# A change to a kernel

A Trainium2 kernel in Tile. Each change is traced through the code before it is run; then its result is given, and at the end why.

## The inputs

From the reference program:

~~~python
D_MODEL = 2048
BATCH = 1
SEQ = 256
DEPTH = 2
DEC_BATCH = 8
DEC_SEQ = 4
PAST_LEN = 2048
PAGE_SIZE = 128
S5_WIDTH = D_MODEL // 2
CONV_WIDTH = D_MODEL - S5_WIDTH
S5_GROUP_CH = 16
S5_GROUPS = S5_WIDTH // S5_GROUP_CH
S5_STATE = 64
IN_COLS = S5_WIDTH + 2 * CONV_WIDTH
CONV_K = 31
D_FF = (11 * D_MODEL) // 4
FFN_K = 3
PE_DIM = 256
LN_EPS = 1e-5
DT_MIN = 1e-3
DT_MAX = 1e-1
ALPHA = (2.0 * DEPTH) ** 0.25
BETA = (8.0 * DEPTH) ** -0.25
kernel_name = "hymba_s5_conformer_convffn_deepnorm_step"
~~~

The reference program's inputs, by name, type and shape:

~~~text
x_prompt: float32 [1, 256, 2048]
x_sample: float32 [8, 4, 2048]
state_s5_re: float32 [2, 8, 64, 64]
state_s5_im: float32 [2, 8, 64, 64]
cache_conv: float32 [2, 8, 30, 1024]
cache_ffn_conv: float32 [2, 8, 2, 11264]
p_prompt: float32 [2, 1, 256, 256]
p_sample: float32 [2, 8, 4, 256]
w_in: float32 [2, 2048, 3072]
s5_lam_re: float32 [2, 64, 64]
s5_lam_im: float32 [2, 64, 64]
s5_log_dt: float32 [2, 64]
s5_b_re: float32 [2, 64, 64, 16]
s5_b_im: float32 [2, 64, 64, 16]
s5_c_re: float32 [2, 64, 16, 64]
s5_c_im: float32 [2, 64, 16, 64]
s5_d: float32 [2, 64, 16]
s5_w_glu: float32 [2, 1024, 1024]
conv_w: float32 [2, 31, 1024]
conv_b: float32 [2, 1024]
conv_ln_g: float32 [2, 1024]
conv_ln_b: float32 [2, 1024]
w_out: float32 [2, 2048, 2048]
ln1_g: float32 [2, 2048]
ln1_b: float32 [2, 2048]
ffn_w_up: float32 [2, 2048, 11264]
ffn_conv_w: float32 [2, 3, 11264]
ffn_conv_b: float32 [2, 11264]
ffn_w_down: float32 [2, 5632, 2048]
ln2_g: float32 [2, 2048]
ln2_b: float32 [2, 2048]
pe_w: float32 [2, 256, 2048]
pe_w_gate: float32 [2, 2048, 2048]
ln3_g: float32 [2, 2048]
ln3_b: float32 [2, 2048]
~~~

## The kernel

This version passes the check below. Parts that the changes do not touch are left out, as marked.

~~~python
from contextlib import ExitStack
import concourse.bass as bass
import concourse.tile as tile
from concourse import mybir
from concourse.masks import make_identity
F32 = mybir.dt.float32
F32R = mybir.dt.float32r
I32 = mybir.dt.int32
AF = mybir.ActivationFunctionType
OP = mybir.AluOpType
P = 128
DM = 2048
KD = DM // P
SEQ = 256
NB = 8
NT = 4
TOK = SEQ + NB * NT
DEPTH = 2
# ... lines 19 to 23 left out
CVC = 8
# ... lines 25 to 30 left out
CW = 30 + SEQ + 1
CS = CK - 1 + NT + 1
CBW = CW + NB * CS
STW = CBW - 3
EW = 2 + SEQ + NB * 6
TG = TOK // 3
STEP = 4
NCH = TOK // STEP
UB = 8
SB = 8
SPLIT_AHEAD = 2
RAW_BUFS = 4
SUB_BUFS = 5
LO_BUFS = 4
RATE = (1.05, 0.9)
SETUP_RATE = 3
BANK = 1400.0
TICK = 2
U_LAG = 8000.0
BACK_LAG = 7000.0
LOAD_LAG = 8000.0
PS_LAG = 1500.0
PJ_LAG = 6000.0
Q_LAG = 3000.0
W1 = 8
MEAN = 4
B_LAG = 6000.0
M0_LAG = 8000.0
# ... lines 59 to 64 stand in the diff
NATIVE = 10
G_CUT = (32, 40, 64, 64)
U_AT = {1: [4], 2: [5], 3: [6], 4: [7]}
PRM = {}
_o = 0
for _n, _w in (("ln1_g", 16), ("ln1_b", 16), ("ln2_g", 16), ("ln2_b", 16),
               ("conv_b", 8), ("conv_ln_g", 8), ("conv_ln_b", 8), ("s5_d", 8),
               ("ffn_conv_w0", 88), ("ffn_conv_w1", 88), ("ffn_conv_w2", 88), ("ffn_conv_b", 88)):
    PRM[_n] = _o
    _o += _w
NPRM = _o
NMIX = PRM["ffn_conv_w0"]
EPARTS = ((0, 1), (2, 3, 4, 5), (6, 7), (8, 9), (10, 11, 12, 13), (14, 15))
def _order(mat, ms, ks, g):
    ms, ks = list(ms), list(ks)
    out = [(mat, k, m) for k in ks for m in ms[:g]]
    for m in ms[g:]:
        out += [(mat, k, m) for k in ks]
    return out
def layer_phases():
    ph = [("u0", _order("w_in", range(4), range(KD), 4))]
    for j in range(CVC):
        ph.append((f"p{j}", _order("w_in", [8 + j, 16 + j], range(KD), 0)))
        if j in U_AT:
            ph.append((f"v{j}", _order("w_in", U_AT[j], range(KD), 0)))
    ph.append(("g", _order("s5_w_glu", range(8), range(8), 4)))
    ph.append(("o", _order("w_out", range(KD), range(KD), 5)))
    for z, ms in enumerate(EPARTS[:3]):
        ph.append((f"e{z}", _order("pe_w", ms, range(PEK), 0)))
    j0 = 0
    for h, n in enumerate(FH):
        ms = [m for j in range(j0, j0 + n) for m in (j, FF + j)]
        ph.append((f"up{h}", _order("ffn_w_up", ms, range(KD), 5 if h == 0 else 0)))
# ... lines 98 to 101 left out
        ph.append((f"dn{h}", dn))
        j0 += n
    for z, ms in enumerate(EPARTS[3:]):
        ph.append((f"e{3 + z}", _order("pe_w", ms, range(PEK), 0)))
    ph.append(("pg", _order("pe_w_gate", range(KD), range(KD), 5)))
    return ph
PHASES = layer_phases()
NBLK = sum(len(b) for _, b in PHASES)
NUNIT = NBLK // UB
assert NUNIT * UB == NBLK
class Meter:
    def __init__(self, core, eng):
        self.core, self.eng = core, eng
    def __getattr__(self, name):
        f = getattr(self.eng, name)
        def call(out, *args, **kw):
# ... lines 118 to 122 left out
            self.core.dve_c = max(self.core.dve_c, self.core.pe_t) + cost
# ... lines 124 to 129 left out
        return self.t[ix[1]]
class Core:
    def __init__(self, tc, a, ctx):
        self.tc, self.nc, self.a, self.ctx = tc, tc.nc, a, ctx
        self.V = Meter(self, tc.nc.vector)
        self.pe_t = self.pe_l = self.dve_t = self.dve_c = 0.0
        self.freed = []
        self.scan = None
        self.rate = SETUP_RATE
        self.bg = []
        self.late, self.timed = [], []
        self.evq, self.ev_pos, self.acc_n = [], 0, 0
        self.lz, self.lz_n = None, 0
        self.pos = 0
        self.next_dma = 0
        self.next_hi = 0
        self.next_lo = 0
        self.raw = {}
# ... lines 148 to 153 stand in the diff
            u = self.next_dma
            t = self.wp.tile([P, UB * P], F32, tag="wraw", name="wraw", bufs=RAW_BUFS)
            self.nc.sync.dma_start(t, self.a["wts"][u])
            self.raw[u] = t
            self.next_dma += 1
    def stream_hi(self, upto):
        upto = min(upto, self.nblk // SB - 1)
        while self.next_hi <= upto:
            s = self.next_hi
            if s < NATIVE:
                self.stream_dma(s)
                self.sub[s] = [self.raw.pop(s)]
                self.next_hi += 1
                self.stream_dma(s + RAW_BUFS - 1)
                continue
            self.stream_dma(s + 1)
            hi = self.wp.tile([P, SB * P], F32R, tag="whi", name="whi", bufs=SUB_BUFS)
            self.nc.scalar.activation(hi, self.raw[s], AF.Copy)
            self.sub[s] = [hi]
            self.next_hi += 1
    def stream_lo(self, upto):
        upto = min(upto, self.nblk // SB - 1)
        while self.next_lo <= upto:
# ... lines 177 to 182 left out
            self.V.tensor_tensor(lo, self.raw.pop(s), self.sub[s][0].bitcast(F32), OP.subtract)
            self.sub[s].append(lo)
            self.next_lo += 1
            self.freed.append((s + RAW_BUFS, self.dve_c + FREE_LAG))
    def next_block(self):
        s, o = divmod(self.pos, SB)
        if o == 0:
# ... lines 190 to 193 left out
            self.sub.pop(s - 1, None)
        if o % TICK == 0:
            if s < NATIVE:
                self.need(2 * s + o // 4)
            self.tick()
        self.pos += 1
        return [w[:, o * P:(o + 1) * P] for w in self.sub[s]]
    def start(self, gen, rate):
        b = [gen, rate, 0.0]
        self.bg.append(b)
        return b
    def defer(self, n, fn):
        self.late.append([n, fn])
    def at(self, ns, fn):
        self.timed.append((self.pe_t + ns, fn))
    def run_timed(self, force=False):
        for x in list(self.timed):
# ... lines 211 to 216 stand in the diff
    def tick(self):
        for x in self.late:
            x[0] -= 1
        while self.late and self.late[0][0] <= 0:
            self.late.pop(0)[1]()
        while self.freed and self.freed[0][1] <= self.pe_t:
            self.stream_dma(self.freed.pop(0)[0])
        self.run_timed()
        if self.scan:
            self.scan[2] = min(self.scan[2] + self.rate * (self.pe_t - self.pe_l), BANK)
            while self.scan and self.scan[2] > 0 and self.step(self.scan):
                pass
        self.pe_l = self.pe_t
        for b in list(self.bg):
            if b is self.scan:
                continue
            b[2] = min(b[2] + b[1], 2 * b[1])
            while b[2] > 0 and self.step(b):
                pass
    def step(self, b):
        t = self.dve_t
        try:
            cost = next(b[0])
        except StopIteration:
            if b in self.bg:
                self.bg.remove(b)
            if b is self.scan:
                self.scan = None
            return False
        if cost is None:
            return False
        b[2] -= self.dve_t - t if b is self.scan else cost
        return True
    def finish(self, b):
        while b in self.bg:
            self.step(b)
            self.run_timed(True)
    def among(self, gens):
        while gens:
# ... lines 256 to 276 left out
    def need(self, k):
        while self.lz is not None and self.lz_n <= k + LOOK:
# ... lines 279 to 283 left out
    def acc_tile(self):
        while self.evq and self.evq[0][0] <= self.acc_n - 5:
            self.evict()
        self.acc_n += 1
        return self.ps.tile([P, 512], F32, tag="acc", name="acc", bufs=5)
    def evict(self):
        self.evq.pop(0)[1]()
# ... lines 291 to 296 left out
    def run(self, blocks, xs, evac, sums=None, wide=False):
# ... lines 298 to 300 left out
        for _, k, m in blocks:
# ... lines 302 to 306 left out
            if m not in accs:
                if wide and len(accs) == 4:
                    accs[m] = (1 << 30, self.ps.tile([P, 512], F32, tag="one", name="acc5", bufs=1))
                else:
                    t = self.acc_tile()
                    accs[m] = (self.acc_n, t)
            out = accs[m][1][:, :TOK]
            n = seen[m]
            first, last = n == 0, n == tot[m] - 1
            if len(w) == 1:
                self.pe_t += 485.0
                nc.tensor.matmul(out, w[0], self.x32[k], start=first, stop=last)
            else:
                xh, xl = xs(k)
                self.pe_t += 400.0
                nc.tensor.matmul(out, w[0], xh, start=first, stop=False)
                if k == k0 and not last and (pend or not seen[m]):
                    nc.tensor.matmul(out, w[1], xh, start=False, stop=False)
                    pend.append((out, w[0], xl))
                else:
                    nc.tensor.matmul(out, w[0], xl, start=False, stop=False)
                    nc.tensor.matmul(out, w[1], xh, start=False, stop=last)
            seen[m] += 1
            if last:
                a, t = accs.pop(m)
# ... lines 332 to 337 stand in the diff
        for b in range(4):
            c = slice(32 * b, 32 * b + 32)
            self.nc.tensor.matmul(out[c], w[:, c], x, start=start, stop=stop, tile_position=(0, 32 * b))
    def ln_begin(self, n):
        return {"n": n, "i": 0}
    def ln_tile(self, tag, bufs=1):
        return self.lp.tile([P, TOK], F32, tag=tag, name=tag, bufs=bufs)
    def ln_banks(self, st, n):
        if st["n"] != DM:
            return [self.acc_tile() for _ in range(n)]
        t = self.ps.tile([P, 2, 512], F32, tag="two", name="lnp", bufs=1)
        return [t[:, i] for i in range(n)]
    def ln_acc(self, st, v, last=False):
        nc = self.nc
        i = st["i"]
        st["i"] += 1
        if i == 0:
            def mean():
                cps = self.ln_banks(st, 1)[0]
                nc.tensor.matmul(cps[:, :TOK], self.ones_d, v, start=True, stop=True)
                st["c"], st["s1"], st["s2"] = self.ln_tile("ln_c"), self.ln_tile("ln_s1"), self.ln_tile("ln_s2")
                nc.scalar.activation(st["c"], cps[:, :TOK], AF.Copy, scale=float(DM) / P)
                st["v0"] = v
            def first():
                self.V.tensor_tensor(v, v, st["c"], OP.subtract)
                nc.scalar.activation(st["s2"], v, AF.Square)
            self.defer(st.get("mean", 2) if st["n"] == DM else MEAN, mean)
            self.defer(2, first)
            return
        def shift():
            if not (last and st.get("pre")):
                self.V.tensor_tensor(v, v, st["c"], OP.subtract)
            st["q"] = self.ln_tile("ln_q", 1)
            nc.scalar.activation(st["q"], v, AF.Square)
        def add():
            if last:
                st["tail"] = (v, st["q"])
                return
            self.V.tensor_tensor(st["s1"], st["v0"] if i == 1 else st["s1"], v, OP.add)
            self.V.tensor_tensor(st["s2"], st["s2"], st["q"], OP.add)
        self.defer(1, shift)
        self.defer(2, add)
    def ln_pre(self, st, v, scale=1.0):
# ... lines 381 to 384 left out
    def ln_finish(self, st, fill=None, keep=False, subs=()):
# ... lines 386 to 393 left out
        st["md"], st["r"] = b1[:, :TOK], b0[:, 8:8 + TOK]
# ... lines 395 to 400 left out
        nc.tensor.matmul(b1[:, :TOK], full, st["s1"], start=True, stop=False)
        fill(0)
        stats(1, 0, tail[0])
        nc.tensor.matmul(b1[:, :TOK], full, tail[0], start=False, stop=True)
# ... lines 405 to 409 left out
        def sub(n=1):
            while subs and n:
                subs.pop(0)()
# ... lines 413 to 446 left out
        nc.tensor.matmul(b0[:, 8:8 + TOK], self.ones_d[:TG], dg.rearrange("p z t -> p (z t)"),
# ... lines 448 to 474 left out
    def prm(self, name, i):
        if name in ("ln3_g", "ln3_b"):
            return self.ln3[:, self.layer, int(name == "ln3_b"), i:i + 1]
        o = PRM[name] + i
        if o >= NMIX:
            return self.parf[:, o - NMIX:o - NMIX + 1]
        return self.par[:, o:o + 1]
    def ln_layer(self, st, which, fill=None):
        nc = self.nc
        early = 2 if which == 3 else 2
        self.ln_finish(st, fill, subs=[lambda m=m: self.ln_sub(st, self.x32[m]) for m in range(early)])
        gb = [(self.prm(f"ln{which}_g", m), self.prm(f"ln{which}_b", m)) for m in range(KD)]
        def norm(m):
            t = self.ln_scale(st, self.x32[m])
            g, b = gb[m]
            nc.scalar.activation(self.xh[m], t, AF.Identity, bias=b, scale=g)
            nc.scalar.activation(self.x32[m], t, AF.Identity, bias=b, scale=g)
# ... lines 492 to 497 left out
    def setup(self, mp):
        nc, a = self.nc, self.a
        C = DEPTH * NPAIR
        V = self.V
        room = [(self.stack_tile(mp).rearrange("p s w -> p (s w)"), 4 * STW // C)]
        room += [(self.sm[n].rearrange("p q i m -> p (q i m)"), k) for n, k in (("e", 16), ("o", 13))]
        used = [0]
        def tl(w=C):
            k = -(-w // C)
            while used[0] + k > room[0][1]:
                room.pop(0)
# ... lines 509 to 511 left out
            return room[0][0][:, o:o + w]
# ... lines 513 to 516 left out
        def exp_parts(x, y, n, r, acc, si):
# ... lines 518 to 522 left out
            V.tensor_scalar(acc, r, 1.0 / 40320.0, None, op0=OP.mult)
            for f in (5040.0, 720.0, 120.0, 24.0, 6.0, 2.0, 1.0):
                V.scalar_tensor_tensor(acc, acc, 1.0 / f, r, op0=OP.add, op1=OP.mult)
            V.tensor_scalar(si.bitcast(I32), n, 127.0, 8388608.0, op0=OP.add, op1=OP.mult)
            return acc, si
# ... lines 528 to 618 left out
        self.pe_t += 1700.0
# ... lines 620 to 624 left out
    def wait(self, ns):
        t = self.pe_t + ns
        for _ in range(40):
            if self.pe_t >= t:
                return
            yield None
    def until(self, t):
        yield from self.wait(t - self.pe_t)
    def big_tile(self):
        return self.pp.tile([P, 4 * STW], F32R, tag="big", name="big", bufs=1)
    def stack_tile(self, mp, j=0):
        if j % 2:
            return self.big_tile().bitcast(F32).rearrange("p (s w) -> p s w", s=4)
        return mp.tile([P, 4, STW], F32, tag="stack", name="stack", bufs=1)
# ... lines 639 to 665 left out
    def s5_out(self, l, c, cc, bc, pw, bs, work):
# ... lines 667 to 670 left out
        cb = cc.rearrange("p q i o -> p q (i o)").rearrange("p q (k w) -> p q k w", k=1).to_broadcast(shp)
        ap = [self.aP[:, i, :, sl].rearrange("p k q -> p q k").rearrange("p q (k o) -> p q k o", o=1)
              .to_broadcast(shp) for i in range(2)]
        V.tensor_tensor(m1, cb, ap[0], OP.mult)
        V.tensor_tensor(m2, cb, ap[1], OP.mult)
        yield 1.0
        V.tensor_tensor(pw[:, :, 0, 1:5], m1[:, :, :, :CIN], m2[:, :, :, CIN:], OP.subtract)
        V.scalar_tensor_tensor(pw[:, :, 1, 1:5], m1[:, :, :, CIN:], -1.0, m2[:, :, :, :CIN],
                               op0=OP.mult, op1=OP.subtract)
        nc.scalar.activation(pw[:, :, 0, 0], cc[:, :, 0], AF.Copy)
        nc.scalar.activation(pw[:, :, 1, 0], cc[:, :, 1], AF.Copy, scale=-1.0)
        yield 1.0
        shp = [P, 4, 2 * CIN]
        s1, s2 = work(shp), work(shp)
        bb = bc.rearrange("p q i o -> p q (i o)")
        qq = [self.q[:, i, sl].rearrange("p (q o) -> p q o", o=1).to_broadcast(shp) for i in range(2)]
        V.tensor_tensor(s1, bb, qq[0], OP.mult)
        V.tensor_tensor(s2, bb, qq[1], OP.mult)
        for g in range(2):
            h = slice(g * ST, (g + 1) * ST)
            V.tensor_tensor(bs[h, :, 0, g], s1[h, :, :CIN], s2[h, :, CIN:], OP.subtract)
            V.tensor_tensor(bs[h, :, 1, g], s1[h, :, CIN:], s2[h, :, :CIN], OP.add)
        yield 1.0
    def s5_steps(self, bs, pw, kp):
# ... lines 695 to 700 stand in the diff
                                 pw[:, q, i, 0:4].rearrange("p k o -> p (k o)"), start=(i == 0), stop=(i == 1),
                                 tile_position=(0, 32 * q))
        kv = kps[:, :4 * CIN].rearrange("p (k o) -> p k o", o=CIN)
        for g in range(2):
            nc.scalar.activation(kp[:, 3:7, g], kv, AF.Copy, scale=self.mask2[:, g:g + 1])
    def s5_early(self, l, pool):
        nc, V, eng = self.nc, self.V, self.nc.sync
        def once(n, shp):
            return pool.tile(shp, F32, name=n, tag=n, bufs=1)
        pw, bs, kp = once("pw", [P, 4, 2, 5, CIN]), once("bsm", [P, 4, 2, 2, CIN]), once("kp", [P, 7, 2, CIN])
        sd = once("s5de", [P, S5C])
        o = PRM["s5_d"]
        eng.dma_start(sd, self.a["prm"][l][:, o:o + S5C])
        nc.gpsimd.memset(bs, 0.0)
        nc.gpsimd.memset(kp[:, 0:3], 0.0)
        def work(shp):
            n = 1
# ... lines 718 to 746 left out
    def s5(self, l, mp):
# ... lines 748 to 768 left out
        def work(shp):
            while finals:
                finals.pop(0)()
# ... lines 772 to 809 left out
        def load_u(c):
            us = mp.tile([P, 4, NCH], F32, name="ust", tag="ust", bufs=2)
            d = self.u_d[c][0].rearrange("(q c) s n -> c q s n", q=4)
            for s in range(4):
                nc.sync.dma_start(us[32 * s:32 * s + 32], d[:, :, s])
            return us
        def make_e(c, bt, qb=None):
            m = bt
            if not early:
                m = work([P, 4, 2, ST])
                yield from self.s5_into(m, bt, qb)
            mf = m.rearrange("p q i s -> p (q i) s")
            ef = em.rearrange("p q i m -> p (q i) m")
            for g in range(2):
                nc.scalar.activation(ef[:, :, g * ST:(g + 1) * ST], mf, AF.Copy, scale=self.mask2[:, g:g + 1])
        def make_o(c, cc, bc=None):
            if early:
                pk = cc
# ... lines 828 to 834 stand in the diff
                self.at(PS_LAG + 500.0, lambda: state.update(k=False))
                yield None
                k0 = kp[:, 3].rearrange("p g o -> p (g o)")
                V.scalar_tensor_tensor(k0, self.eye, self.prm("s5_d", c), k0, op0=OP.mult, op1=OP.add)
                kd = self.dp.tile([P, 7 * 2 * CIN], F32, tag="k_d", name="k_d", bufs=2)
                G.dma_start(kd, kp.rearrange("p k g o -> p (k g o)"))
                pk = pw[:, :, :, 1:5]
            while state["p"] < c - 1:
                yield None
            of = om.rearrange("p q i (r g o) -> p (q i) r g o", g=2, o=CIN)
            pf = pk.rearrange("p q i k o -> p (q i) k o")
            for g in range(2):
                h = slice(g * ST, (g + 1) * ST)
                nc.scalar.activation(of[h, :, :, g], pf[h], AF.Copy)
            if early:
                self.at(PS_LAG, lambda: state.update(o=c))
                return
            def back():
                load_t(c, kd)
                self.at(LOAD_LAG, lambda: state.update(o=c))
            self.at(BACK_LAG, back)
        def tables(c):
            tb = mp.tile([P, 2, N4], I32, tag="stb", name="stb", bufs=1)
            shp = [P, 4, NCH]
            f = self.fint[:, cols(c)].rearrange("p (q o) -> p q o", o=1).to_broadcast(shp)
            n = self.tix.rearrange("p (o n) -> p o n", o=1).to_broadcast(shp)
            tv = tb.rearrange("p k (q n) -> p k q n", n=NCH)
            G.tensor_tensor(tv[:, 1], n, f, OP.mult)
            G.tensor_tensor(tb[:, 0], tb[:, 1], self.quart.to_broadcast([P, N4]), OP.add)
            m = self.mag[:, cols(c)].rearrange("p (q o) -> p q o", o=1).to_broadcast(shp)
            k = self.keep.rearrange("p (o n) -> p o n", o=1).to_broadcast(shp)
            for i in range(2):
                G.tensor_tensor(d0[:, i], k, m, OP.mult)
            f = tb.bitcast(F32)
            self.at(2500.0, lambda: nc.scalar.activation(f, tb, AF.Sin, scale=6.283185307179586 / 4294967296.0))
            return f
# ... lines 871 to 876 stand in the diff
            return v
        def scan(c, v, tb):
            shp = [P, 2, N4]
            cosb, sinb = [tb[:, k:k + 1].to_broadcast(shp) for k in range(2)]
            A, B = work(shp), work(shp)
            V.tensor_tensor(A, v[:, :, :N4], cosb, OP.mult)
            V.tensor_tensor(B, v[:, :, :N4], sinb, OP.mult)
            yield 1.0
            V.tensor_tensor(A[:, 0], A[:, 0], B[:, 1], OP.add)
            V.tensor_tensor(A[:, 1], A[:, 1], B[:, 0], OP.subtract)
            yield 1.0
            Af = A.rearrange("p r t -> p (r t)")
            V.tensor_tensor_scan(Af, d0.rearrange("p r q n -> p (r q n)"), Af, 0.0, OP.mult, OP.add)
            yield 1.0
            V.tensor_tensor(B, A, cosb, OP.mult)
            yield 1.0
            V.tensor_tensor(A, A, sinb, OP.mult)
            yield 1.0
            Av, Bv = [t.rearrange("p r (q n) -> p r q n", n=NCH) for t in (A, B)]
            e = SEQ // STEP
            while state["p"] < c - 1:
                yield None
            for i in range(2):
                G.tensor_copy(H[:, i, :, e:], h0[:, 4 * c:4 * c + 4, i])
            V.tensor_tensor(H[:, 0, :, 1:e], Bv[:, 0, :, 0:e - 1], Av[:, 1, :, 0:e - 1], OP.subtract)
            V.tensor_tensor(H[:, 1, :, 1:e], Av[:, 0, :, 0:e - 1], Bv[:, 1, :, 0:e - 1], OP.add)
            yield 1.0
            def final():
                f = fin[:, 4 * c:4 * c + 4]
                G.tensor_tensor(f[:, :, 0, 0:1], Bv[:, 0, :, e - 1:e], Av[:, 1, :, e - 1:e], OP.subtract)
                G.tensor_tensor(f[:, :, 1, 0:1], Av[:, 0, :, e - 1:e], Bv[:, 1, :, e - 1:e], OP.add)
                for i in range(2):
                    G.tensor_tensor(f[:, :, i, 1:], f[:, :, i, 1:], Bv[:, i, :, e:], OP.add)
            finals.append(final)
# ... lines 911 to 916 stand in the diff
                self.strips(o, om[:, q, 0], H[:, 0, q], False, False)
                self.strips(o, om[:, q, 1], H[:, 1, q], False, True)
            return y
        def gelu(c, y):
            y5 = mp.tile([P, N4], F32, tag="y5", name="y5", bufs=1)
            w = mp.tile([P, N4], F32, tag="yw", name="yw", bufs=1)
            nc.scalar.activation(w, y[:, :N4], AF.Square)
            nc.scalar.activation(y5, y[:, :N4], AF.Copy)
            self.at(PS_LAG + 1000.0, lambda: state.update(y=False))
            nc.scalar.activation(w, w, AF.Identity, bias=1.0, scale=0.044715)
            yield from self.wait(1500.0)
            V.tensor_tensor(w, w, y5, OP.mult)
            nc.scalar.activation(w, w, AF.Tanh, scale=0.7978845608028654)
            yield from self.wait(1000.0)
            V.scalar_tensor_tensor(w, w, 1.0, y5, op0=OP.add, op1=OP.mult)
            d = self.dp.tile([P, 4, NCH], F32, tag="y_d", name="y_d", bufs=2)
            G.dma_start(d, w.rearrange("p (q n) -> p q n", n=NCH))
            dv = d.rearrange("(r c) q n -> c r q n", r=4)
            u = self.u32[c].rearrange("p (r n) -> p r n", r=4)
            def back():
                for q in range(4):
                    nc.sync.dma_start(u[32 * q:32 * q + 32], dv[:, :, q])
                self.gdone.append((c, self.pe_t + LOAD_LAG))
# ... lines 940 to 942 left out
        state = {"i": -1, "p": -1, "e": -1, "o": -1, "y": False, "k": False}
        finals = []
        def prep():
            if l == 0:
                yield from self.wait(Q_LAG)
            while l and not self.u_d:
# ... lines 949 to 952 left out
            for c in range(S5C):
                while state["i"] < c - 1:
                    yield None
                yield from make_e(c, *ge)
                state["e"] = c
                if c + 1 < S5C:
                    self.at(B_LAG, lambda: nxt.append(load_e(c + 1, nc.sync)))
                yield from make_o(c, *go)
                if c + 1 < S5C:
                    go = load_o(c + 1, nc.sync)
                    while not nxt:
                        yield None
                    ge = nxt.pop()
                    yield from self.wait(3000.0)
            self.rate = RATE[l]
        def main():
            if l == 0:
                yield from self.wait(M0_LAG)
            G.memset(om, 0.0)
# ... lines 972 to 978 stand in the diff
                state["i"] = c
                yield from self.wait(PS_LAG)
                yield from scan(c, v, tb)
                if c + 1 < S5C:
                    tb = tables(c + 1)
                streams.insert(0, tail(c, us.pop(c)))
        def loads():
            for c in range(S5C):
                while c not in self.u_d or state["p"] < c - 2:
                    yield None
                yield from self.until(self.u_d[c][1])
                us[c] = load_u(c)
                self.at(LOAD_LAG, lambda c=c: ready.add(c))
        def tail(c, us):
# ... lines 993 to 999 stand in the diff
            state["p"] = c
            yield from self.wait(PS_LAG)
            yield from gelu(c, y)
        nxt = []
        go0 = load_o(0, nc.gpsimd)
        bt0 = None if early else self.s5_load(l, 0, mp, nc.gpsimd, "b")
        if l:
            G.tensor_copy(kp[:, 0, 0, 0:1], self.x32[0][:, 0:1])
        G.memset(bs, 0.0)
        G.memset(kp[:, 0:3], 0.0)
        G.memset(H[:, :, :, 0:1], 0.0)
        if l == 0:
            self.rate = SETUP_RATE
            yield from self.setup(mp)
        us, ready = {}, set()
        streams = [loads(), prep(), main()]
        yield from self.among(streams)
        nc.gpsimd.dma_start(a["fin"][l], fin)
    def mixer(self, l, ph):
        nc, a = self.nc, self.a
        V = self.V
        with self.tc.tile_pool(name="mx", bufs=1) as mp:
            self.u32 = [mp.tile([P, TOK], F32, name=f"u32_{c}", tag=f"u32_{c}") for c in range(S5C)]
            cvo = [mp.tile([P, TOK], F32, name=f"cvo_{c}", tag=f"cvo_{c}") for c in range(CVC)]
            self.u_d, self.gdone = {}, []
            scan = self.scan = self.start(self.s5(l, mp), 0.0)
            def ev_u(m, acc):
                t = self.u32[m].rearrange("p (s n) -> p s n", s=STEP)
                nc.scalar.activation(t, acc.rearrange("p (n s) -> p s n", s=STEP), AF.Copy)
                d = self.dp.tile([P, STEP, NCH], F32, tag=f"u_d{m}", name=f"u_d{m}", bufs=1)
                nc.gpsimd.dma_start(d, t)
                self.u_d[m] = (d, self.pe_t + U_LAG)
            self.run(ph["u0"], self.xs, ev_u)
            cst = self.ln_begin(CVC * P)
            stacks, cbuf, cws = {}, {}, {}
            def taps(j):
                cws[j] = mp.tile([P, 4, 8, 32], F32, tag="cw", name="cw", bufs=1)
                nc.gpsimd.dma_start(cws[j], a["convw"][l, j])
            def stack(j):
                cb, d = cbuf.pop(j)
                out = self.stack_tile(mp, j)
                def back(eng):
                    for s in range(4):
                        eng.dma_start(out[32 * s:32 * s + 32], d[:, s:s + STW].rearrange("(b c) w -> c b w", b=4))
                back(nc.gpsimd if j < CVC - 1 else nc.sync)
                nc.gpsimd.dma_start(a["convo"][l, j], d)
                stacks[j] = out
            def window(t, b, off):
                w = t[:, b, off:off + (NB - 1) * CS + NT]
                return bass.AP(tensor=w.tensor, offset=w.offset, ap=[list(w.ap[0]), [CS, NB], [1, NT]])
            gsplit = set()
            def split_g(force=False, n=S5C):
                while n and self.gdone and (force or self.gdone[0][1] <= self.pe_t):
                    c = self.gdone.pop(0)[0]
# ... lines 1054 to 1082 stand in the diff
                        part["v"] = t
                        return
                    nc.scalar.activation(t, acc, AF.Tanh, scale=0.5)
                    v = part["v"]
                    def glu():
                        V.scalar_tensor_tensor(cb[:, 30:30 + SEQ], t[:, :SEQ], 1.0, v[:, :SEQ],
                                               op0=OP.add, op1=OP.mult)
                        new = cb[:, CW:].rearrange("p (b t) -> p b t", t=CS)[:, :, CK - 1:CK - 1 + NT]
                        V.scalar_tensor_tensor(new, t[:, SEQ:].rearrange("p (b t) -> p b t", t=NT), 1.0,
                                               v[:, SEQ:].rearrange("p (b t) -> p b t", t=NT),
                                               op0=OP.add, op1=OP.mult)
                        nc.gpsimd.dma_start(d, cb)
# ... lines 1095 to 1107 stand in the diff
                split_g()
                while k not in gsplit:
                    self.step(scan)
                    self.run_timed(True)
                    split_g(True)
                return self.xh[8 + k], self.xl[8 + k]
            def ev_g(m, acc):
                t = mp.tile([P, TOK], F32, tag="cvt", name="gt", bufs=3)
                nc.scalar.activation(t, acc, AF.Tanh, scale=0.25)
                w = mp.tile([P, TOK], F32, tag="cvt", name="gt", bufs=3)
                V.scalar_tensor_tensor(w.rearrange("p (n s) -> p s n", s=STEP),
                                       t.rearrange("p (s n) -> p s n", s=STEP), 1.0,
                                       self.u32[m].rearrange("p (s n) -> p s n", s=STEP), op0=OP.add, op1=OP.mult)
# ... lines 1121 to 1131 stand in the diff
            self.flush()
            self.ln_finish(cst, lambda z: z and fill(z), keep=True)
            th = {}
            def c_norm(j):
                t = self.ln_scale(cst, cvo[j])
                nc.scalar.activation(cvo[j], t, AF.Identity, bias=self.prm("conv_ln_b", j),
                                     scale=self.prm("conv_ln_g", j))
                nc.scalar.activation(t, cvo[j], AF.Tanh, scale=0.5)
                th[j] = t
            def c_silu(j):
                V.scalar_tensor_tensor(cvo[j], th.pop(j), 1.0, cvo[j], op0=OP.add, op1=OP.mult)
                self.split_hi(8 + j, cvo[j], 0.5)
            self.lazy(self.pipeline(CVC, ((0, lambda j: self.ln_sub(cst, cvo[j])), (1, c_norm), (2, c_silu),
                                          (3, lambda j: self.split_lo(8 + j, cvo[j], 0.5)))))
            if G_CUT[2] < G_CUT[3]:
                fill(2)
            self.load_p(l, mp)
            st = self.ln_begin(DM)
# ... lines 1150 to 1152 left out
            def ev_o(m, acc):
                V.scalar_tensor_tensor(self.x32[m], self.x32[m], 1.0 if m == KD - 1 else ALPHA, acc,
                                       op0=OP.mult, op1=OP.add)
                self.ln_acc(st, self.x32[m], m == KD - 1)
# ... lines 1157 to 1160 left out
    def load_p(self, l, mp):
        nc = self.nc
        t = self.big_tile()
        self.phi, self.plo = [t[:, i * PEK * TOK:(i + 1) * PEK * TOK].rearrange("p (k t) -> p k t", k=PEK)
                              for i in range(2)]
        p32 = mp.tile([P, PEK, TOK], F32, name="p32", tag="sw", bufs=4)
# ... lines 1167 to 1169 left out
    def embed_part(self, ph, z, e):
        self.run(ph[f"e{z}"], lambda k: (self.phi[:, k], self.plo[:, k]),
                 lambda m, acc: self.nc.scalar.activation(e[m % 8], acc, AF.Copy, scale=0.5))
    def ffn(self, l, ph, st, e8):
        nc, a = self.nc, self.a
        V = self.V
        with self.tc.tile_pool(name="ff", bufs=1) as fp:
            self.parf = fp.tile([P, NPRM - NMIX], F32, name="parf", tag="parf")
            nc.sync.dma_start(self.parf, a["prm"][l][:, NMIX:])
# ... lines 1179 to 1183 left out
            hh = [fp.tile([P, TOK], F32R, name=f"hh{i}", tag=f"hh{i}") for i in range(nh)]
            hl = [fp.tile([P, TOK], F32R, name=f"hl{i}", tag=f"hl{i}") for i in range(nh)]
# ... lines 1186 to 1189 left out
            def ev_up(m, acc):
# ... lines 1191 to 1194 left out
                es = e[:, 2 + SEQ:].rearrange("p (b x) -> p b x", x=6)
                nc.gpsimd.tensor_copy(es[:, :, 0:2], cache[:, z])
                nc.scalar.activation(e[:, 2:2 + SEQ], acc[:, :SEQ], AF.Copy)
                nc.scalar.activation(es[:, :, 2:6], acc[:, SEQ:].rearrange("p (b t) -> p b t", t=NT), AF.Copy)
                o = fp.tile([P, EW], F32, tag="fo", name="fo", bufs=3)
                w = EW - 2
                nc.scalar.activation(o[:, :w], e[:, 2:EW], AF.Identity,
                                     bias=self.prm("ffn_conv_b", m), scale=self.prm("ffn_conv_w2", m))
                V.scalar_tensor_tensor(o[:, :w], e[:, 1:EW - 1], self.prm("ffn_conv_w1", m), o[:, :w],
                                       op0=OP.mult, op1=OP.add)
                V.scalar_tensor_tensor(o[:, :w], e[:, 0:EW - 2], self.prm("ffn_conv_w0", m), o[:, :w],
                                       op0=OP.mult, op1=OP.add)
                nc.gpsimd.tensor_copy(stage[:, z, :, 0], e[:, SEQ:EW:6])
                nc.gpsimd.tensor_copy(stage[:, z, :, 1], e[:, SEQ + 1:EW:6])
# ... lines 1209 to 1211 left out
                g = half.pop(j)
# ... lines 1213 to 1215 left out
                h = th[:, :TOK]
                V.tensor_tensor(h[:, :SEQ], g[:, :SEQ], o[:, :SEQ], OP.mult)
                V.tensor_tensor(h[:, SEQ:].rearrange("p (b t) -> p b t", t=NT),
# ... lines 1219 to 1224 left out
            def ev_d0(m, acc):
                V.scalar_tensor_tensor(self.x32[m], self.x32[m], ALPHA, acc, op0=OP.mult, op1=OP.add)
            def ev_dn(m, acc):
                V.tensor_tensor(self.x32[m], self.x32[m], acc, OP.add)
                if last:
                    self.ln_acc(st, self.x32[m], m == KD - 1)
# ... lines 1231 to 1247 left out
    def samp4(self, t):
        w = t[:, SEQ + 2:SEQ + 2 + (NB - 1) * 6 + NT]
        return bass.AP(tensor=w.tensor, offset=w.offset, ap=[list(w.ap[0]), [6, NB], [1, NT]])
    def embed(self, l, ph, st, e8):
        nc, a = self.nc, self.a
        V = self.V
        with self.tc.tile_pool(name="pg", bufs=1) as ep:
            e = e8 + [ep.tile([P, TOK], F32, name=f"e{m}", tag=f"e{m}") for m in range(8, KD)]
# ... lines 1256 to 1258 left out
            def ev(m, acc):
                t = ep.tile([P, TOK], F32, tag="et", name="et", bufs=2)
                nc.scalar.activation(t, acc, AF.Tanh, scale=0.5)
                V.scalar_tensor_tensor(t, t, 1.0, e[m], op0=OP.add, op1=OP.mult)
                V.scalar_tensor_tensor(self.x32[m], self.x32[m], 1.0 if m == KD - 1 else ALPHA, t,
                                       op0=OP.mult, op1=OP.add)
                self.ln_acc(st3, self.x32[m], m == KD - 1)
                if m == 6:
                    self.ln_pre(st3, self.x32[KD - 1], ALPHA)
            self.run(ph["pg"], self.xs, ev, wide=True)
# ... lines 1269 to 1273 left out
        def out(m):
            t = self.ln_scale(st3, self.x32[m])
            nc.scalar.activation(self.x32[m], t, AF.Identity, bias=self.prm("ln3_b", m), scale=self.prm("ln3_g", m))
# ... lines 1277 to 1279 left out
    def build(self):
# ... lines 1281 to 1288 left out
        self.x32 = [pp.tile([P, TOK], F32, name=f"x32_{k}") for k in range(KD)]
        self.xh = [pp.tile([P, TOK], F32R, name=f"xh_{k}") for k in range(KD)]
        self.xl = [pp.tile([P, TOK], F32R, name=f"xl_{k}") for k in range(KD)]
# ... lines 1292 to 1306 left out
        e = SEQ // STEP
# ... lines 1308 to 1320 left out
        C = DEPTH * NPAIR
# ... lines 1322 to 1327 left out
        for l in range(DEPTH):
            self.layer = l
            self.par = pp.tile([P, NMIX], F32, name="par", tag="par", bufs=1)
            nc.sync.dma_start(self.par, a["prm"][l][:, :NMIX])
            st = self.mixer(l, ph)
            with tc.tile_pool(name="e8", bufs=1) as ep:
                e8 = [ep.tile([P, TOK], F32, name=f"e{m}", tag=f"e{m}") for m in range(8)]
# ... lines 1335 to 1340 left out
def _pack(inp):
# ... lines 1342 to 1355 left out
    def feat(xp, xs):
        x = np.concatenate([xp.reshape(SEQ, -1), xs.reshape(NB * NT, -1)], 0)
        return np.ascontiguousarray(x.T)
    o["xt"] = feat(f["x_prompt"], f["x_sample"]).reshape(KD, P, TOK)
    o["pt"] = np.stack([feat(f["p_prompt"][l], f["p_sample"][l]).reshape(PEK, P, TOK).transpose(1, 0, 2)
                        for l in range(DEPTH)])
    prm = np.zeros((DEPTH, P, NPRM), np.float32)
    for l in range(DEPTH):
        def put(name, v):
            v = v.reshape(-1, P).T
            prm[l, :, PRM[name]:PRM[name] + v.shape[1]] = v
        for n in ("ln1_g", "ln1_b", "ln2_g", "ln2_b", "conv_b", "conv_ln_g", "conv_ln_b",
# ... lines 1368 to 1371 left out
    o["prm"] = prm
    o["ln3"] = np.stack([f[n].reshape(DEPTH, KD, P) for n in ("ln3_g", "ln3_b")], 1).transpose(3, 0, 1, 2)
# ... lines 1374 to 1376 left out
    o["s5par"] = np.stack([st(f["s5_lam_re"]), st(f["s5_lam_im"]), st(ld)], 1)
    b = np.stack([f[n].reshape(DEPTH, S5C, 4, 2, ST, CIN) for n in ("s5_b_re", "s5_b_im")], 4)
    b = b.transpose(0, 1, 3, 6, 2, 4, 5).reshape(DEPTH, S5C, 1, 32, 4, 2, ST)
    o["s5b"] = np.broadcast_to(b, (DEPTH, S5C, 4, 32, 4, 2, ST)).reshape(DEPTH, S5C, P, 4, 2, ST)
    def by_state(names, order):
        v = np.stack([f[n].transpose(order).reshape(DEPTH, NPAIR, 2, ST, CIN) for n in names], 2)
# ... lines 1383 to 1385 left out
    o["h0"] = np.stack([f[n].reshape(DEPTH, NB, NPAIR, 2, ST).transpose(0, 3, 4, 2, 1).reshape(DEPTH, P, NPAIR, NB)
                        for n in ("state_s5_re", "state_s5_im")], 3)
    cw = np.zeros((DEPTH, CVC, 4, 32, 4, 8, 32), np.float32)
    w = np.zeros((DEPTH, 32, CVC * P), np.float32)
    w[:, :CK] = f["conv_w"]
    w = w.reshape(DEPTH, 8, 4, CVC, 4, 32).transpose(0, 3, 2, 5, 4, 1)
    for i in range(32):
        cw[:, :, :, i, :, :, i] = w[:, :, :, i]
    o["convw"] = cw.reshape(DEPTH, CVC, P, 4, 8, 32)
    cv = np.zeros((DEPTH, CVC, P, CBW), np.float32)
    cc = f["cache_conv"].reshape(DEPTH, NB, CK - 1, CVC, P).transpose(0, 3, 4, 1, 2)
    for b in range(NB):
        cv[..., CW + b * CS:CW + b * CS + CK - 1] = cc[:, :, :, b]
# ... lines 1399 to 1405 left out
OUTS = {
    "y": (KD, P, TOK),
    "fin": (DEPTH, P, NPAIR, 2, 9),
    "convo": (DEPTH, CVC, P, CBW),
    "ffno": (DEPTH, P, FF, 2, 9, 2),
}
def _unpack(r):
    import numpy as np
    y = r["y"].reshape(DM, TOK)
    yp = np.ascontiguousarray(y[:, :SEQ].T).reshape(1, SEQ, DM)
    ys = np.ascontiguousarray(y[:, SEQ:].T).reshape(NB, NT, DM)
# ... lines 1417 to 1419 left out
    cp = np.ascontiguousarray(co[..., SEQ:SEQ + CK - 1].transpose(0, 3, 1, 2)).reshape(DEPTH, 1, CK - 1, CVC * P)
    cs = co[..., CW:].reshape(DEPTH, CVC, P, NB, CS)[..., NT:NT + CK - 1]
    cs = np.ascontiguousarray(cs.transpose(0, 3, 4, 1, 2)).reshape(DEPTH, NB, CK - 1, CVC * P)
# ... lines 1423 to 1440 left out
~~~

## The check

Each version is built for the chip and then run in the instruction-level simulator with its race detector on. The run must end, and the outputs must be finite and agree with the reference within bounds. A version can fail by a data race, a semaphore race, a deadlock, NaN or inf, wrong values, a read of memory that it has not written, or a refusal by the build. The simulator fills memory that was never written with NaN and refuses most reads of bytes that still belong to an earlier tile. Tile gives a tile its slot at its first write; tiles of one tag take their slots in the order in which the code first writes them, while other ready work may be reordered; a deadlock over slots is found when the kernel is built.

## Change 1, to the kernel above

~~~diff
--- before.py
+++ after.py
@@ -59,6 +59,8 @@
 L0_LAG = 4000.0
 LOOK = 1
 FREE_LAG = 500.0
+ISSUE_SPAN = 6000.0
+ISSUE_MAX = 420
 EARLY_LAG = 7000.0
 EARLY_RATE = 0.5
 EV_GAP = 10
@@ -148,6 +150,7 @@
         self.sub = {}
         self.nblk = DEPTH * NBLK
         self.early = {}
+        self.side, self.issued = [], []
     def stream_dma(self, upto):
         upto = min(upto, self.nblk // UB - 1)
         while self.next_dma <= upto:
@@ -211,6 +214,11 @@
             if force or x[0] <= self.pe_t:
                 self.timed.remove(x)
                 x[1]()
+    def room(self, n):
+        self.issued = [x for x in self.issued if x[0] > self.pe_t - ISSUE_SPAN]
+        return sum(x[1] for x in self.issued) + n <= ISSUE_MAX
+    def spent(self, n):
+        self.issued.append((self.pe_t, n))
     def flush(self):
         while self.late:
             self.late.pop(0)[1]()
@@ -332,6 +340,8 @@
                 self.evq.append((a, lambda m=m, t=t: evac(m, t[:, :TOK])))
             if self.evq and self.pos - self.ev_pos >= EV_GAP:
                 self.evict()
+            if self.side:
+                self.side.pop(0)()
         while self.evq:
             self.evict()
     def strips(self, out, w, x, start, stop):
@@ -695,6 +705,7 @@
         nc = self.nc
         kps = self.ps.tile([P, 512], F32, tag="one", name="kps", bufs=1)
         self.pe_t += 400.0
+        self.spent(64)
         for i in range(2):
             for q in range(4):
                 nc.tensor.matmul(kps[32 * q:32 * q + 32, :4 * CIN], bs[:, q, i].rearrange("p g c -> p (g c)"),
@@ -828,7 +839,7 @@
             else:
                 yield from self.s5_out(l, c, cc, bc, pw, bs, work)
                 yield from self.wait(PJ_LAG)
-                while state["y"]:
+                while state["y"] or not self.room(64):
                     yield None
                 state["k"] = True
                 self.s5_steps(bs, pw, kp)
@@ -871,6 +882,7 @@
         def inject(us):
             v = self.ps.tile([P, 2, 512], F32, tag="two", name="bu", bufs=1)
             self.pe_t += 1000.0
+            self.spent(128)
             for q in range(4):
                 for i in range(2):
                     self.strips(v[:, i, q * NCH:(q + 1) * NCH], em[:, q, i], us[:, q], True, True)
@@ -911,6 +923,7 @@
         def project(c, us):
             y = self.ps.tile([P, 512], F32, tag="one", name="y", bufs=1)
             self.pe_t += 1500.0
+            self.spent(192)
             for q in range(4):
                 o = y[:, q * NCH:(q + 1) * NCH]
                 self.strips(o, tms[c % 2][:, q], us[:, q], True, False)
@@ -972,7 +985,7 @@
             tb = tables(0)
             initial()
             for c in range(S5C):
-                while c not in ready or state["e"] < c:
+                while c not in ready or state["e"] < c or not self.room(128):
                     yield None
                 self.rate = RATE[l]
                 v = inject(us[c])
@@ -993,7 +1006,7 @@
             yield from self.wait(PJ_LAG)
             while finals:
                 finals.pop(0)()
-            while state["o"] < c or state["k"]:
+            while state["o"] < c or state["k"] or not self.room(192):
                 yield None
             state["y"] = True
             y = project(c, us)
@@ -1054,29 +1067,41 @@
                     self.split_x(8 + c, self.u32[c])
                     gsplit.add(c)
                     n -= 1
-            def conv(j):
-                st, cw = stacks.pop(j), cws.pop(j)
-                o = self.acc_tile()
-                for k in range(8):
-                    self.tick()
+            def conv(j, behind=None):
+                st, cw, o = stacks.pop(j), cws.pop(j), []
+                def step(k):
+                    if not k:
+                        o.append(self.acc_tile())
                     self.pe_t += 500.0
+                    self.spent(32)
                     if j == CVC - 3 and k >= 4:
                         split_g(n=1)
                     for b in range(4):
-                        nc.tensor.matmul(o[32 * b:32 * b + 32, :SEQ], cw[:, b, k], st[:, b, 4 * k:4 * k + SEQ],
+                        nc.tensor.matmul(o[0][32 * b:32 * b + 32, :SEQ], cw[:, b, k], st[:, b, 4 * k:4 * k + SEQ],
                                          start=(k == 0), stop=False, tile_position=(0, 32 * b))
                     for b in range(4):
-                        nc.tensor.matmul(o[32 * b:32 * b + 32, SEQ:TOK], cw[:, b, k], window(st, b, CW + 4 * k),
+                        nc.tensor.matmul(o[0][32 * b:32 * b + 32, SEQ:TOK], cw[:, b, k],
+                                         window(st, b, CW + 4 * k),
                                          start=False, stop=(k == 7), tile_position=(0, 32 * b))
-                nc.scalar.activation(cvo[j], o[:, :TOK], AF.Identity, bias=self.prm("conv_b", j))
-                self.ln_acc(cst, cvo[j], j == CVC - 1)
+                    if k == 7:
+                        nc.scalar.activation(cvo[j], o[0][:, :TOK], AF.Identity, bias=self.prm("conv_b", j))
+                        self.ln_acc(cst, cvo[j], j == CVC - 1)
+                        if behind:
+                            behind()
+                return [lambda k=k: step(k) for k in range(8)]
+            def conv_now(j):
+                while self.side:
+                    self.side.pop(0)()
+                for f in conv(j):
+                    self.tick()
+                    f()
             for j in range(CVC):
                 cb = mp.tile([P, CBW], F32, tag="cbuf", name="cbuf", bufs=1)
                 nc.gpsimd.dma_start(cb, a["convi"][l, j])
                 d = self.dp.tile([P, CBW], F32, tag="cb_d", name="cb_d", bufs=2)
                 cbuf[j] = (cb, d)
                 part = {}
-                def ev(m, acc):
+                def ev(m, acc, cb=cb, d=d, part=part):
                     t = mp.tile([P, TOK], F32, tag="cvt", name="cvt", bufs=3)
                     if m < 16:
                         nc.scalar.activation(t, acc, AF.Copy, scale=0.5)
@@ -1095,13 +1120,18 @@
                         part["done"] = True
                     self.defer(2, glu)
                 self.run(ph[f"p{j}"], self.xs, ev)
+                def behind(j=j, part=part):
+                    if j:
+                        taps(j - 1)
+                    while "done" not in part:
+                        self.late.pop(0)[1]()
+                    stack(j)
+                while self.side:
+                    self.side.pop(0)()
                 if j > 1:
-                    conv(j - 2)
-                if j:
-                    taps(j - 1)
-                while "done" not in part:
-                    self.late.pop(0)[1]()
-                stack(j)
+                    self.side = conv(j - 2, behind)
+                else:
+                    behind()
                 if j in U_AT:
                     self.run(ph[f"v{j}"], self.xs, ev_u)
             def xs_g(k):
@@ -1121,11 +1151,11 @@
                 self.split_x(m, w, 0.25)
             sums = self.sums(ph["g"])
             self.run(ph["g"][:G_CUT[0] - 12], xs_g, ev_g, sums)
-            conv(CVC - 2)
+            conv_now(CVC - 2)
             taps(CVC - 1)
             self.run(ph["g"][G_CUT[0] - 12:G_CUT[0]], xs_g, ev_g, sums)
             self.finish(scan)
-            conv(CVC - 1)
+            conv_now(CVC - 1)
             def fill(z):
                 self.run(ph["g"][G_CUT[z]:G_CUT[z + 1]], xs_g, ev_g, sums)
             fill(0)
~~~

### Trace

1. The diff, in order.
 - Constants: `ISSUE_SPAN` 6000 and `ISSUE_MAX` 420. Python only.
 - `self.side, self.issued` lists.
 - `room` and `spent`: a budget read against `pe_t`.
 - `run`: after each block, pops one closure from `self.side`.
 - `s5_steps`, `inject`, `project`: `spent` of 64, 128, 192. Three `while` waits gain `not self.room(...)`.
 - `conv`: now returns eight closures. Tile `o` (tag `acc`, 5 bufs) is made in step 0. `cw` and `stack` are read over eight blocks; `behind` follows step 7.
 - `ev` binds `cb`, `d`, `part` as defaults. `taps`, the forced glu and `stack` move into `behind`.
 - `conv_now` replaces the two direct calls near the g phase.

2. Who supplies `stacks` and `cws`? `conv(j - 2, behind)` pops both as soon as it is called. j=0: `behind()` directly, giving `stack(0)`. j=1: `behind()` gives `taps(0)`, `stack(1)`. j=2: `conv(0)` finds both; its `behind` gives `taps(1)`, `stack(2)` after step 7. j=3: `while self.side: self.side.pop(0)()` precedes `conv(1)`, so `cws[1]` exists. j=7: `conv(5)` finds `cws[5]` from `behind(6)`. `behind(7)` then gives `taps(6)`, `stack(7)` within the first eight g blocks, and the g run has 32 − 12 = 20 blocks. `conv_now(6)` finds both; `taps(7)` precedes `conv_now(7)`. No key is missing.

3. Could `cw` (one buffer) or the stack tiles be overwritten under the matmuls? `behind` runs after step 7's matmuls are in the code, so the new `cw` write follows the last read of the old one, and Tile puts the release wait there. `stack(j)` reuses the slot of j−2 (same parity), whose last readers are steps 0 to 7 of `conv(j - 2)`. Closed.

4. Late closure names: `glu` can now be traced in the next iteration. It uses `cb`, `d` and `part` of the enclosing `ev`, bound by `cb=cb, d=d, part=part`. `v = part["v"]` uses the same dictionary. `behind(j=j, part=part)` is bound as well, and `step` receives `k=k`. Correct data on every trip.

5. Does `cbuf` with `bufs=1` still rotate? For j=0 and 1 `behind()` forces glu at once; for j=2..4 run `v{j}` has 16 blocks, hence eight ticks, and glu normally follows within them; `behind` at block 7 forces it in any case. For j=5 no `v` run follows. Iteration 6 makes `cb` and writes it from `convi` on the gpsimd queue before `glu(5)` is traced; that glu comes at the second tick of `p6`, or from `behind` at block 7.
 So the first write of cb6 stands in the code before the last accesses of cb5. Is that a cycle? cb6's load needs cb5's release, which needs glu(5) on Vector and the copy `dma_start(d, cb)`. Those need cb5, the two `cvt` tiles already written, and `d5`; none needs cb6. The blocked load is not ready, while the d5 copy becomes ready and may be placed earlier. A single tag order (cb5 then cb6) is kept. No cycle of data or slots results. The same holds for j=6 into 7.

6. PSUM `acc` slots. In `p` phases one group is open at a time (`_order` with g=0), so the conv tile makes two, plus queued evacuations and at most the mean tile; five suffice. In the g run with j=7, g=4: block 0 opens m0, then conv(5) opens `o`, then m1, m2, m3, which is exactly five. Evacuations of p7 were emptied by `while self.evq`. Conv(5) releases its tile after block 7, and conv(6) takes that one after block 19, with m0..m3 still open. Slots come from a free pool, so m0 being oldest is no obstacle. m0..m3 finish at block 32 and are evacuated before conv(7). Closed.

7. Do interleaved matmuls disturb an open accumulation? Conv has its own bank, and the PSUM page of the Trainium skill states that a starting matmul clears bits only in the bank and quadrants it writes. Within conv, the `SEQ:TOK` matmul with `start=False` meets bits that the `:SEQ` start cleared at k=0 in the same quadrant, so it overwrites, then adds. Step order is unchanged.

8. Layer-norm order: `ln_acc(cst, cvo[j], ...)` still goes j=0..7, and `late` is a first-in list whose head gates the rest, so `mean` sets `st["c"]` before any `shift`. `split_g(n=1)` in conv(5) now occurs inside the g run; `xh[8+c]` was last used by `p7`, traced before. `xs_g` itself splits any missing k.

9. Can the budget stall the build? `room` frees only as `pe_t` moves. Under `tick` each block moves it by 400 or 485, so waits end. Under `finish` and the `xs_g` loop, `self.step(scan)` runs without blocks; `wait` is capped at 40 tries, whereas the new condition has no cap. After `conv_now(6)` the window holds 8·32 = 256; 256 + 192 = 448 > 420. If `project(5)` were still pending there, the loop at k=5 would never end.

10. Is it pending? At `finish` itself k=7 has been split, so every project has run and no gate remains. Demand per layer is at most 8·384 + 8·256 = 5120 over roughly 200 µs, about 26 per µs, against 70 allowed. After `v4`, 96 blocks and three convs, about 55 µs, remain for the last chunks; conv in a run alone fills about 213 of 420, leaving room for 192. `conv(5)` also expects four chunks to be ready for splitting. So g most probably meets k=5 after its project, but `among` and the costs in `Meter` are left out, so this is not settled.

11. Weighed: names, slots, banks and reuse close. The riskiest new access is cb6's load against glu(5), closed by `bufs=1` release ordering and the bound `cb=cb`. The residual danger is the uncapped `room` wait in the forced `xs_g` loop, possible but not shown to be reached. A pass is the likelier forecast; a hang would be the way it fails.

Verdict before the run: it passes the check (chance of passing: 64 in 100).

### Result

The version deadlocked.

~~~text
DeadlockException: Deadlock detected!
Tile cbuf_2934 (needed by I-2935, InstDMACopy from kernel.py::1100) is waiting for a slot of tag 'cbuf' (without tag= or offset=, a tile's tag is its name) of pool 'mx' (bufs=1); all of that tag's slots are held by cbuf_2643.
If the tiles on a line above must be live at the same time, raise bufs= for their tag or give some of them another tag.
  line 1467, in kernel: with tile.TileContext(nc) as tc:
~~~

## Trying a fix

The load `nc.gpsimd.dma_start(cb, a["convi"][l, j])` (I-2935) writes cbuf_2934 and waits for the single `cbuf` slot in pool `mx`, held by cbuf_2643. The change moved the forced `glu` from the loop body into `behind`. Where no `v` run follows, at j=5 and j=6, the last `ev` defers `glu` at the end of `p{j}`, and the next iteration traces its load first. The old buffer's last accesses, `glu` and `nc.gpsimd.dma_start(d, cb)`, then stand behind the load that needs their release, the copy on the same queue. That is the likely pair; step 5 saw this order but wrongly cleared it. A repair can trace `glu` before the next `cb` is written. The end of the loop body covers every j and leaves the spread convolutions and `stack` in `behind`.

~~~diff
--- before.py
+++ after.py
@@ -1135,4 +1135,6 @@
                 if j in U_AT:
                     self.run(ph[f"v{j}"], self.xs, ev_u)
+                while "done" not in part:
+                    self.late.pop(0)[1]()
             def xs_g(k):
                 split_g()
~~~

Every access to one `cbuf` now precedes the first write of the next, so one slot suffices. The pops keep the order of `late`, and `glu` is always either done or queued there. Tracing already reached the exit of `TileContext`, which makes an endless `room` wait unlikely, and the patch does not move `pe_t`. Remaining risks are a hidden slot deadlock in `acc`, whose five tiles are all held during g, or in `stack` and `cw`. A pass is likelier. Chance of passing: 77 in 100.

The patched version passed the check.

The run confirms that tracing `glu` before the next trip's `cb` load removes the deadlock for the check; the patched version was not run on a chip. It does not single out the same-queue copy as the blocker, nor tell j=5 from j=6. The patch cures the fault and keeps the spread convolutions. It gives up only the later tracing of `glu` where no `v` run follows. The same loop could stand right after the `p{j}` run.

## Why change 1 failed

The deciding rule comes from the message and the code's order: with `bufs=1`, the next tile's first write waits for the release of the old tile, and that release waits for every access of the old tile. An access traced after the write can therefore leave the build stuck. Before the change, `while "done" not in part` ran in the loop body of every trip, ahead of the next load. The delayed `stack(j)` does not need that protection, since it reads only `d`.

On a chip. The build stops while the instructions are being ordered, so no program exists and nothing reaches a chip.

The trace in hindsight. Step 5 found the place and dismissed it: "The blocked load is not ready, while the d5 copy becomes ready and may be placed earlier." It relied on work traced later passing a load blocked on a slot, although load and copy are both `nc.gpsimd` DMAs. Other ready work may be reordered, but this kernel runs under `tc.manual_schedule()`, where each engine issues its instructions in the order in which the kernel wrote them, so the copy cannot pass the load. The build refutes its conclusion "No cycle of data or slots results".

Step 11's "`bufs=1` release ordering" keeps the old bytes from being overwritten but does not close this fault, because that release waits on the later accesses. Steps 9 and 10 named an uncapped `room` wait as the possible hang; the patched version leaves it unchanged and passed, so it did not stop that build. Their figures 448 and 213 recount correctly, and 5120 does for layer 0.

To carry over. When a change delays deferred work past a loop turn, check each tag whose tiles that work touches. With `bufs=N`, the safe order traces every access of a tile before the first write of the tile N places later in the tag; here N is 1. With `bufs=1`, a later access is safe only if it can be issued while that write still waits.
